# A change to a kernel

A Trainium2 kernel in raw Bass for eight cores. Each change is traced through the code before it is run; then its result is given, and at the end why.

## The inputs

From the reference program:

~~~python
D_MODEL = 1024
BATCH = 8
SEQ = 2048
DEPTH = 1
N_HEADS_A = 8
HEAD_DIM_A = 64
V_DIM_A = 2 * HEAD_DIM_A
QK_WIDTH = N_HEADS_A * 2 * HEAD_DIM_A
ATTN_WIDTH = N_HEADS_A * V_DIM_A
Q_BLOCK = 128
N_GROUPS_B = 8
CHUNK = 128
GMLP_WIDTH = 1024
GROUP_DIM_B = GMLP_WIDTH // N_GROUPS_B
N_BUCKETS = 32
MAX_DISTANCE = 128
D_FF = 2816
N_SUBLAYERS = 3
N_BRANCHES = 2
EPS = 1e-6
COL_Q = 0
COL_K = COL_Q + QK_WIDTH
COL_V = COL_K + QK_WIDTH
COL_U = COL_V + ATTN_WIDTH
COL_GV = COL_U + GMLP_WIDTH
COL_GATE = COL_GV + GMLP_WIDTH
IN_COLS = COL_GATE + N_BRANCHES * D_MODEL
kernel_name = "hybrid_diffattn_gmlp_macaron_adaln"
def setup_inputs(seed: int = 0) -> dict:
    key = jax.random.key(seed)
    ks = jax.random.split(key, 32)
    f32 = jnp.float32
    L, D = DEPTH, D_MODEL
    def nrm(k, shape, fan_in):
        return jax.random.normal(k, shape, f32) * (fan_in ** -0.5)
    def gain(k, shape):
        return 1.0 + 0.05 * jax.random.normal(k, shape, f32)
    return {
        "x": jax.random.normal(ks[0], (BATCH, SEQ, D), f32),
        "c": jax.random.normal(ks[1], (BATCH, D), f32),
        "w_ada": nrm(ks[2], (L, D, N_SUBLAYERS * 3 * D), D) * 0.5,
        "b_ada": 0.02 * jax.random.normal(ks[3], (L, N_SUBLAYERS * 3 * D), f32),
        "w_ffn1_gate": nrm(ks[4], (L, D, D_FF), D),
        "w_ffn1_up": nrm(ks[5], (L, D, D_FF), D),
        "w_ffn1_down": nrm(ks[6], (L, D_FF, D), D_FF),
        "w_in": nrm(ks[7], (L, D, IN_COLS), D),
        "q_norm_g": gain(ks[8], (L, HEAD_DIM_A)),
        "k_norm_g": gain(ks[9], (L, HEAD_DIM_A)),
        "lam_q1": 0.1 * jax.random.normal(ks[10], (L, HEAD_DIM_A), f32),
        "lam_k1": 0.1 * jax.random.normal(ks[11], (L, HEAD_DIM_A), f32),
        "lam_q2": 0.1 * jax.random.normal(ks[12], (L, HEAD_DIM_A), f32),
        "lam_k2": 0.1 * jax.random.normal(ks[13], (L, HEAD_DIM_A), f32),
        "subln_g": gain(ks[14], (L, V_DIM_A)),
        "rel_bias_table": 0.5 * jax.random.normal(ks[15], (N_BUCKETS, N_HEADS_A), f32),
        "gmlp_ln_g": gain(ks[16], (L, GMLP_WIDTH)),
        "gmlp_ln_b": 0.02 * jax.random.normal(ks[17], (L, GMLP_WIDTH), f32),
        "w_spatial": nrm(ks[18], (L, N_GROUPS_B, CHUNK, CHUNK), CHUNK),
        "b_spatial": 1.0 + 0.05 * jax.random.normal(ks[19], (L, N_GROUPS_B, CHUNK), f32),
        "w_a_proj": nrm(ks[20], (L, ATTN_WIDTH, D), ATTN_WIDTH),
        "w_b_proj": nrm(ks[21], (L, GMLP_WIDTH, D), GMLP_WIDTH),
        "w_o": nrm(ks[22], (L, D, D), D),
        "w_ffn2_gate": nrm(ks[23], (L, D, D_FF), D),
        "w_ffn2_up": nrm(ks[24], (L, D, D_FF), D),
        "w_ffn2_down": nrm(ks[25], (L, D_FF, D), D_FF),
    }
~~~

## The kernel

This version passes the check below. Parts that the changes do not touch are left out, as marked.

~~~python
import math
import numpy as np
from contextlib import ExitStack
import concourse.bass as bass
import concourse.mybir as mybir
from concourse.bass_utils import run_bass_kernel_spmd
F32 = mybir.dt.float32
BF16 = mybir.dt.bfloat16
U8 = mybir.dt.uint8
AF = mybir.ActivationFunctionType
ALU = mybir.AluOpType
D = 1024
S = 2048
DFF = 2816
NCH = 8
NT = 4
TB = 512
H = 8
EPS = 1e-6
COL_Q, COL_K, COL_V, COL_U, COL_GV, COL_GATE = 0, 1024, 2048, 3072, 4096, 5120
SLOT = 6144
NSLOT = 3
NFG = 11
LAM_INIT = 0.8 - 0.6 * math.exp(-0.3 * 0)
A_BADA = 0
A_GQ = 72
A_GK = 73
A_GSUB = 74
A_LAM = 75
A_ID = A_LAM + 256
A_GSB = A_ID + 128
NA = A_GSB + 128
B_TRI = 0
B_WST = 128
B_LNG = B_WST + 1024
B_LNB = B_LNG + 8
B_BS = B_LNB + 8
NB = B_BS + 1024
def _pk(W, c0, c1):
    n = c1 - c0
    return np.ascontiguousarray(W[:, c0:c1].reshape(8, 128, n).transpose(1, 0, 2).reshape(128, 8 * n))
Q_PLAN = {3: [("u", 0), ("b", 0), ("att", 0), ("att", 2), ("att", 4), ("att", 6), ("a", 2)],
# ... lines 43 to 45 left out
def slice_list():
    order = [("ada", k) for k in range(18)] + [("ffn1", g) for g in range(NFG)]
    order += [(k, i) for k in ("u", "gv") for i in range(2)] + [("b", i) for i in range(4)]
    order += [("att", h) for h in range(H)] + [("a", i) for i in range(4)] + [("wo", i) for i in range(2)]
    return order + [("ffn2", g) for g in range(NFG)]
def slice_size(kind):
    return {"ada": 4096, "ffn1": 6144, "ffn2": 6144, "att": 3072}.get(kind, 4096)
# ... lines 53 to 83 left out
        parts.append(a.astype(np.float32, copy=False))
    return np.ascontiguousarray(np.concatenate(parts, axis=1))
def rel_bucket_np(n):
    n = np.asarray(n)
    max_exact = 16
    nf = np.maximum(n, 1).astype(np.float32)
    large = max_exact + (np.log(nf / np.float32(max_exact)) / np.float32(math.log(128 / max_exact))
                         * np.float32(32 - max_exact)).astype(np.int32)
    large = np.minimum(large, 31)
    return np.where(n < max_exact, n, large)
def build_consts(inp):
    cA = np.zeros((128, NA), np.float32)
    cA[:, A_BADA:A_BADA + 72] = inp["b_ada"][0].reshape(72, 128).T
    cA[:, A_GQ] = np.tile(inp["q_norm_g"][0], 2)
    cA[:, A_GK] = np.tile(inp["k_norm_g"][0], 2)
# ... lines 99 to 118 left out
def slice_offsets():
    offs, o = {}, 0
    for key in slice_list():
        offs[key] = o
        o += slice_size(key[0])
    return offs, o
Q_ORDER = (7, 0, 6, 1, 5, 2, 4, 3)
UNITS = (("q", 3), ("k", 0), ("k", 1), ("k", 2), ("k", 3), ("q", 0), ("q", 2), ("q", 1))
UNIT_RANK = {("q", 3): 1, ("q", 0): 2, ("q", 2): 3, ("q", 1): 4, ("k", 0): 1, ("k", 1): 2, ("k", 2): 3, ("k", 3): 4}
MM_TURNS = (0, 8, 9, 16, 18, 24, 27, 32)
NRM_TURNS = (3, 11, 12, 19, 21, 27, 30, 35)
V_TURNS = (4, 14, 22, 29)
T0 = -20
LAG_T = 6
def attention_steps():
    return [(h, Qb, jp) for h in range(H) for Qb in Q_ORDER for jp in range(Qb + 1)]
def attention_fill():
    fill = {}
    for u in range(8):
        fill.setdefault(T0 + 2 * u, []).append(("mm", 0, u))
        fill.setdefault(T0 + 2 * u + 3, []).append(("nrm", 0, u))
    for u in range(4):
        fill.setdefault(T0 + 1 + 4 * u, []).append(("v", 0, u))
    for h in range(1, H):
        for kind, turns in (("mm", MM_TURNS), ("nrm", NRM_TURNS), ("v", V_TURNS)):
            for u, t in enumerate(turns):
                fill.setdefault(36 * (h - 1) + t, []).append((kind, h, u))
    return fill
def ring_table(order, banks):
    bank, before = {}, {}
    for n, key in enumerate(order):
        bank[key] = banks[n % len(banks)]
        before[key] = order[n - len(banks)] if n >= len(banks) else None
    return bank, before
def ffn1_steps():
    out = [("sq", 0), ("sum", 0), ("rs", 0), ("sq", 1), ("sum", 1), ("rs", 1)]
    out += [("ada", k) for k in range(4)] + [("nt", 0), ("G", 0, 0), ("G", 0, 1), ("nt", 1)]
    out += [("sq", 2), ("sum", 2), ("rs", 2), ("G", 1, 0), ("G", 1, 1), ("nt", 2)]
    out += [("sq", 3), ("sum", 3), ("rs", 3), ("G", 2, 0), ("G", 2, 1), ("nt", 3), ("G", 3, 0), ("G", 3, 1)]
    out += [("ada", 4), ("ada", 5)]
    halves = [("D", i, p) for i in range(44) for p in range(2)]
    at = 0
    def down():
        nonlocal at
        key = halves[at]
        out.append(key)
        at += 1
        i, p = key[1:]
        if p == 1 and 7 <= i <= 40 and (i - 7) % 3 == 0:
            out.append(("ada", 6 + (i - 7) // 3))
        if p == 1 and i >= 40:
            if i > 40:
                out.append(("sum", 4 + i - 41))
                out.append(("rs", 4 + i - 41))
            if i > 41:
                out.append(("mod", 4 + i - 42))
            if i < 43:
                out.append(("sq", 4 + i - 40))
    down()
    down()
    for i in range(4, 44):
        out.append(("G", i, 0))
        down()
        if i < 8:
            down()
        out.append(("G", i, 1))
        down()
    while at < 88:
        down()
    return out
def ffn2_steps():
    out = [("mod", 9), ("G", 0, 0), ("sqh", 11, 0), ("G", 0, 1), ("sqh", 11, 1)]
    for i in range(44):
        for p in range(2):
            if i < 43:
                out.append(("G", i + 1, p))
            out.append(("D", i, p))
            if (i, p) == (0, 1):
                out += [("sum", 11), ("rs", 11), ("mod", 10)]
            if (i, p) == (1, 0):
                out.append(("mod", 11))
    return out
def ffn_banks(steps):
    ring = []
    for key in steps:
        if key[0] == "D":
            ring += [("down", key[1], 4 * key[2] + d) for d in range(4)]
        elif key[0] in ("sum", "ada"):
            ring.append(key)
    return ring_table(ring, (4, 5, 6, 7))
# ... lines 209 to 216 left out
        for half in range(2):
# ... lines 218 to 241 left out
def last_steps(NS):
    out = []
    for n in range(8):
        out.append(("turn", NS + n))
        if n % 2 == 0:
            out.append(("ag", n // 2))
    for n in range(32):
        out.append(("ay", n))
        if n + 4 < 32:
            out.append(("ag", n + 4))
    return out
def build_program():
    nc = bass.Bass("TRN2", target_bir_lowering=False)
    offs, WTOT = slice_offsets()
    steps = attention_steps()
    NS = len(steps)
# ... lines 258 to 267 left out
    F_STEPS = (ffn1_steps(), ffn2_steps())
    G_STEPS = gmlp_steps()
    A_STEPS = last_steps(NS)
# ... lines 271 to 277 left out
    xT_d = nc.dram_tensor("xT", [D, S], F32, kind="ExternalInput").ap()
    cv_d = nc.dram_tensor("cv", [128, 8], F32, kind="ExternalInput").ap()
    cA_d = nc.dram_tensor("cA", [128, NA], F32, kind="ExternalInput").ap()
    cB_d = nc.dram_tensor("cB", [128, NB], F32, kind="ExternalInput").ap()
    cC_d = nc.dram_tensor("cC", [32, 264], F32, kind="ExternalInput").ap()
    wb_d = nc.dram_tensor("wblob", [128, WTOT], F32, kind="ExternalInput").ap()
    out_d = nc.dram_tensor("outT", [D, S], F32, kind="ExternalOutput").ap()
    scr_h = nc.dram_tensor("ebscr", [8, 384], BF16, kind="Internal")
    xs_d = nc.dram_tensor("xspill", [NT, 128, 8 * TB], F32, kind="Internal").ap()
    xT_v = xT_d.rearrange("(c p) t -> p c t", p=128)
    out_v = out_d.rearrange("(c p) t -> p c t", p=128)
    with ExitStack() as st:
        def sem(name):
            return st.enter_context(nc.semaphore(name))
        ARENA = 212000
        arena = st.enter_context(nc.sbuf_tensor("arena", [128, ARENA], U8))
        psum = st.enter_context(nc.psum_tensor("psum", [128, 8, 512], F32))
        def view(off, dtype, n):
            nb = n * (4 if dtype == F32 else 2)
            assert off % 4 == 0 and off + nb <= ARENA, (off, nb)
            return arena[:, off:off + nb].bitcast(dtype)
        class Room:
            def __init__(self, at, end):
                self.at, self.end = at, end
            def take(self, dtype, n):
                v = view(self.at, dtype, n)
                self.at += ((n * (4 if dtype == F32 else 2) + 3) // 4) * 4
                assert self.at <= self.end, (self.at, self.end)
                return v
        X_OFF, H_OFF, W_OFF = 0, 65536, 98304
        C_OFF = W_OFF + 36864
        P_OFF = C_OFF + 9216
        U_OFF = P_OFF + 32768
        xb = [view(X_OFF + T * 16384, F32, 8 * TB).rearrange("p (c t) -> p c t", c=8) for T in range(NT)]
        hb = [view(H_OFF + T * 8192, BF16, 8 * TB).rearrange("p (c t) -> p c t", c=8) for T in range(NT)]
        def h_tok(kc, t0, n):
            return hb[t0 // TB][:, kc, t0 % TB:t0 % TB + n]
        fslot = [view(W_OFF + i * 12288, BF16, 6144) for i in range(3)]
        qslot = [view(W_OFF + i * 8192, BF16, 4096) for i in range(4)]
        ada_w = [view((H_OFF if k < 4 else P_OFF) + 8192 * (k % 4), BF16, 4096) for k in range(18)]
# ... lines 318 to 342 left out
            def __init__(self, at):
                r = Room(at, at + 32768)
                self.sq = [r.take(BF16, TB) for _ in range(8)]
                self.tmp = [r.take(F32, TB) for _ in range(2)]
                self.rs = [r.take(F32, TB) for _ in range(4)]
                self.sg = [r.take(F32, TB) for _ in range(2)]
                self.hid = [r.take(BF16, 2 * TB).rearrange("p (j t) -> p j t", j=2) for _ in range(4)]
        fr = [FfnRoom(U_OFF), FfnRoom(P_OFF)]
        norm_room = [fr[0], fr[0], fr[1]]
        norm_sh = [modT[:, 0:8], modT[:, 24:32], modT[:, 48:56]]
        norm_sc = [der[:, 0:8], der[:, 16:24], der[:, 24:32]]
# ... lines 354 to 356 left out
        mbuf = view(U_OFF, BF16, 8 * S).rearrange("p (c t) -> p c t", c=8)
        tbr = [view(U_OFF + 32768, F32, TB), view(W_OFF + 32768, F32, TB), view(W_OFF + 34816, F32, TB)]
        room = Room(X_OFF, X_OFF + 32768)
        cBs = room.take(F32, NB)
        wTm = room.take(BF16, 1024).rearrange("p (g t) -> p g t", g=8)
        gfb = [room.take(F32, 1024) for _ in range(2)]
        vnb = [room.take(BF16, 1024) for _ in range(3)]
        tmpb = [room.take(F32, TB) for _ in range(2)]
        stb = [room.take(F32, 18) for _ in range(3)]
        tri = cBs[:, B_TRI:B_TRI + 128]
# ... lines 367 to 373 left out
        VW = 130
# ... lines 375 to 380 left out
        rcb = [room.take(F32, 8) for _ in range(4)]
        ssb = [room.take(F32, 8) for _ in range(4)]
        junkb = [room.take(F32, 128) for _ in range(2)]
        qfb = [room.take(F32, TB) for _ in range(4)]
        room.at = max(room.at, X_OFF + 49152)
        psqb = [room.take(BF16, TB) for _ in range(3)]
        plrb = [room.take(F32, TB) for _ in range(3)]
        room = Room(X_OFF + 49152, H_OFF)
        tga = [room.take(F32, TB) for _ in range(4)]
        tya = [room.take(F32, TB) for _ in range(2)]
        s_const = sem("const_loaded")
        s_x = [sem("x_loaded%d" % T) for T in range(NT)]
        s_adaw = [sem("ada_slot_loaded%d" % i) for i in range(4)]
        s_wf = [sem("ffn_slot_loaded%d" % i) for i in range(3)]
        s_wd0 = sem("first_down_loaded")
        s_wq = [sem("slot_loaded%d" % i) for i in range(4)]
        s_set = sem("constants_set")
        s_lam = sem("lambda_steps")
        s_lexp = sem("lambda_exps")
        s_silc = sem("silu_of_c")
        s_ebm = sem("bias_row_mm")
        s_ebx = sem("bias_row_exp")
        s_ebw = sem("bias_row_stored")
        s_eb = sem("bias_tile_loaded")
        s_ada = sem("ada_mm")
        s_mod = sem("mod_added")
        s_der = sem("mod_derived")
        s_sq = sem("norm_squares")
        s_sum = sem("norm_sums")
        s_ln = sem("norm_logs")
        s_rs = sem("norm_rs")
        s_nt = sem("first_norm_scaled")
        s_h1 = sem("first_h_written")
        s_nx = sem("norm_scaled")
        s_h = sem("h_written")
        s_gate = [sem("gate_mm%d" % f) for f in range(2)]
        s_up = [sem("up_mm%d" % f) for f in range(2)]
# ... lines 418 to 420 left out
        s_res = [sem("residual%d" % f) for f in range(2)]
        s_xs = [sem("x_parked%d" % T) for T in range(NT)]
        s_xr = [sem("x_back%d" % T) for T in range(NT)]
        s_cB = sem("gmlp_consts_loaded")
        s_wm = sem("spatial_masked")
# ... lines 426 to 477 left out
        def q_loaded(key):
            slot, n = q_place[key]
            return s_wq[slot], 16 * (n + 1)
        def q_slot(key):
            return qslot[q_place[key][0]]
        def f_slot(f, g):
            return (g + 2 * f) % 3
        def f_loaded(f, g):
            return s_wf[f_slot(f, g)], 16 * ((0, (4, 4, 3)[f_slot(f, g)])[f] + g // 3 + 1)
        def w8(ap, n):
            return ap.rearrange("p (k n) -> p k n", k=n)
        def qk_done(n):
            h, u = divmod(n, 8)
            what, T = UNITS[u]
            return (s_qn if what == "q" else s_kn), 4 * h + UNIT_RANK[UNITS[u]]
        def sp_program(sp):
            sp.dma_start(out=cA[:], in_=cA_d).then_inc(s_const, 16)
            sp.dma_start(out=cvs[:], in_=cv_d).then_inc(s_const, 16)
            sp.dma_start(out=cC[0:32, :], in_=cC_d).then_inc(s_const, 16)
            for T in range(NT):
                if T == 2:
                    sp.wait_ge(s_adaw[3], 16)
                sp.dma_start(out=xb[T], in_=xT_v[:, :, T * TB:(T + 1) * TB]).then_inc(s_x[T], 16)
            sp.wait_ge(s_ebx, 1)
            sp.dma_start(out=scr_h.ap(), in_=ebrow[0:8, :]).then_inc(s_ebw, 16)
            sp.wait_ge(s_ebw, 16)
            for k in range(128):
                sp.dma_start(out=EB2[k:k + 1, :, :],
                             in_=bass.AP(scr_h, 127 - k, [[0, 1], [384, 8], [1, 256]])).then_inc(s_eb, 16)
            for T in range(NT):
                sp.wait_ge(s_res[0], 8 * (40 + T) + 8)
                sp.dma_start(out=xs_d[T], in_=view(X_OFF + T * 16384, F32, 8 * TB)).then_inc(s_xs[T], 16)
            sp.wait_ge(s_nx, 16)
            sp.wait_ge(s_sq, 48)
            sp.wait_ge(s_xs[0], 16)
            sp.wait_ge(s_xs[1], 16)
            sp.dma_start(out=cBs[:], in_=cB_d).then_inc(s_cB, 16)
            sp.wait_ge(s_a, 64)
            for T in range(NT):
                sp.wait_ge(s_xs[T], 16)
                if T == 3:
                    sp.wait_ge(s_m, 32)
                sp.dma_start(out=view(X_OFF + T * 16384, F32, 8 * TB), in_=xs_d[T]).then_inc(s_xr[T], 16)
            for T in range(NT):
                for d in range(NCH):
                    sp.wait_ge(s_res[1], 8 * (40 + T) + d + 1)
                    sp.dma_start(out=out_v[:, d, T * TB:(T + 1) * TB], in_=xb[T][:, d, :]).then_inc(s_out, 16)
            sp.wait_ge(s_out, 16 * 32)
        def pool_ada(pool, k):
            if k >= 8:
                pool.wait_ge(s_ada, k - 3)
            pool.dma_start(out=ada_w[k][:], in_=wb_d[:, offs[("ada", k)]:offs[("ada", k)] + 4096]).then_inc(s_adaw[k % 4], 16)
        def pool_ffn(pool, f, g):
            o = offs[(("ffn1", "ffn2")[f], g)]
            sl, sm = fslot[f_slot(f, g)], s_wf[f_slot(f, g)]
            if (f, g) == (0, 0):
                pool.dma_start(out=sl[:, 0:4096], in_=wb_d[:, o:o + 4096]).then_inc(sm, 16)
                return
            if g >= 3:
                pool.wait_ge(s_down[f], 32 * (g - 2))
            pool.dma_start(out=sl[:], in_=wb_d[:, o:o + 6144]).then_inc(sm, 16)
        def pool_q(pool, key):
            n = slice_size(key[0])
            pool.dma_start(out=q_slot(key)[:, 0:n], in_=wb_d[:, offs[key]:offs[key] + n]).then_inc(q_loaded(key)[0], 16)
        def pool_norm(pool, N):
            k, T = divmod(N, 4)
            ro = norm_room[k]
            pool.wait_ge(s_rs, N + 1)
            for c in range(NCH):
                n = 8 * (N - 4) + c
                if n >= 2:
                    pool.wait_ge(s_h, n - 1)
                pool.tensor_tensor(ro.tmp[n % 2][:], xb[T][:, c, :], ro.rs[N % 4][:], ALU.mult).then_inc(s_nx, 1)
        def pool_ln(pool, tt):
            sta = stb[tt % 3]
            if tt >= 3:
                pool.wait_ge(s_vn, tt - 2)
            pool.wait_ge(s_lr, tt + 1)
            pool.tensor_scalar(sta[:, 16:17], sta[:, 12:13], sta[:, 15:16], -1.0, ALU.mult, ALU.mult).then_inc(s_lb, 1)
        def pool_turn(pool, t):
            for kind, h, u in fill.get(t - 2, []):
                if kind == "nrm" and UNITS[u][0] == "k":
                    n = 8 * h + u
                    T = UNITS[u][1]
                    pool.wait_ge(s_plr, n + 1)
                    if h >= 2:
                        pool.wait_ge(s_S, 36 * (h - 1))
                    pool.tensor_tensor(kTs[h % 2][:, T * TB:(T + 1) * TB], qfb[n % 4][:], plrb[n % 3][:],
                                       ALU.mult).then_inc(s_kn, 1)
            for kind, h, u in fill.get(t, []):
                if kind == "mm":
                    n = 8 * h + u
                    pool.wait_ge(s_qf, n + 1)
                    if n >= 3:
                        pool.wait_ge(s_pst, n - 2)
                    pool.tensor_tensor(psqb[n % 3][:], qfb[n % 4][:], qfb[n % 4][:], ALU.mult).then_inc(s_psq, 1)
            if t - 2 in block_of:
                q = block_of[t - 2]
                pool.wait_ge(s_od, 2 * q + 2)
                pool.tensor_tensor(ogb[q % 3][:], odb[q % 3][:], gsb2, ALU.mult).then_inc(s_og, 1)
            if t - 4 in block_of:
                q = block_of[t - 4]
                rs = ssb[q % 4][:, 4:6]
                pool.wait_ge(s_or, q + 1)
                pool.wait_ge(s_og, q + 1)
                if q >= 4:
                    pool.wait_ge(s_tr, q - 3)
                pool.tensor_tensor(onb[q % 4][:], ogb[q % 3][:],
                                   bass.AP(rs.tensor, rs.offset, [list(rs.ap[0]), [1, 2], [0, 128]]),
                                   ALU.mult).then_inc(s_on, 1)
            if t >= 0 and t % 36 == 0 and 2 <= t // 36 + 2 < H:
                h = t // 36 + 2
                pool.wait_ge(s_vm, 4 * (h - 1))
                pool.wait_ge(s_qkm, 8 * (h - 1))
                pool_q(pool, ("att", h))
            if t == 2:
                pool_q(pool, ("a", 0))
                pool_q(pool, ("a", 1))
            if t == 216:
                pool.wait_ge(s_vm, 28)
                pool.wait_ge(s_qkm, 56)
                pool_q(pool, ("a", 2))
            if t == 252:
                pool.wait_ge(s_vm, 32)
                pool.wait_ge(s_qkm, 64)
                pool_q(pool, ("a", 3))
        def pool_program(pool):
            for k in range(4):
                pool_ada(pool, k)
            pool_ffn(pool, 0, 0)
            pool.wait_ge(s_x[2], 16)
            o = offs[("ffn1", 0)]
            pool.dma_start(out=fslot[0][:, 4096:6144], in_=wb_d[:, o + 4096:o + 6144]).then_inc(s_wd0, 16)
            pool_ada(pool, 4)
            pool_ada(pool, 5)
            pool_ffn(pool, 0, 1)
            pool_ada(pool, 6)
            pool_ffn(pool, 0, 2)
            pool_ada(pool, 7)
            for g in range(3, NFG):
                pool_ffn(pool, 0, g)
                pool_ada(pool, g + 5)
            pool_ada(pool, 16)
            pool_ada(pool, 17)
            pool.wait_ge(s_down[0], 32 * 9)
            pool_q(pool, ("u", 0))
            pool.wait_ge(s_down[0], 32 * 10)
            pool_q(pool, ("u", 1))
            pool_norm(pool, 4)
            pool_norm(pool, 5)
            pool.wait_ge(s_down[0], 32 * 11)
            pool_q(pool, ("gv", 0))
            pool_q(pool, ("gv", 1))
            pool_norm(pool, 6)
            for key in G_STEPS:
                if key[0] == "rs":
                    pool_norm(pool, 7)
                elif key[0] == "gv" and key[2] == 1:
                    pool_ln(pool, key[1])
                    if key[1] == 11:
# ... lines 638 to 680 left out
        def pe_norm(pe, N, bank):
            ro = norm_room[N // 4]
            for c in range(NCH):
                pe.wait_ge(s_sq, 8 * N + c + 1)
                mm = pe.matmul(psum[:, bank, :], ones_b[:], ro.sq[c][:], start=(c == 0), stop=(c == NCH - 1))
            mm.then_inc(s_sum, 1)
        def pe_ring_free(pe, f, key):
            old = fbefore[f][key]
            if old is None:
                if f == 0:
                    pe.wait_ge(s_ebx, 1)
                else:
                    pe.wait_ge(s_xo, 32)
            elif old[0] == "down":
                pe.wait_ge(s_res[f], 8 * old[1] + old[2] + 1)
            elif old[0] == "ada":
                pe.wait_ge(s_mod, old[1] + 1)
            else:
                pe.wait_ge(s_ln, old[1] + 1)
        def pe_ada(pe, k):
            key = ("ada", k)
            w = w8(ada_w[k][:], 8)
            bank = fbank[0][key]
            pe.wait_ge(s_adaw[k % 4], 16 * (k // 4 + 1))
            if k == 0:
                pe.wait_ge(s_silc, 1)
            pe_ring_free(pe, 0, key)
            for sub in range(4):
                for kc in range(NCH):
                    mm = pe.matmul(psum[:, bank, sub:sub + 1], w[:, kc, sub * 128:(sub + 1) * 128],
                                   sc_bf[:, kc:kc + 1], start=(kc == 0), stop=(kc == NCH - 1))
            mm.then_inc(s_ada, 1)
        def pe_gate_up(pe, f, i, j):
            g, T = divmod(i, 4)
            sl = fslot[f_slot(f, g)]
            wg, wu = w8(sl[:, 0:2048], 8), w8(sl[:, 2048:4096], 8)
            if T == 0 and j == 0:
                pe.wait_ge(*f_loaded(f, g))
            if g == 0 and j == 0:
                if f == 0:
                    pe.wait_ge(s_h1, 8 * (T + 1))
                else:
                    pe.wait_ge(s_h, 32 + 8 * (T + 1))
            if i > 0:
                pe.wait_ge(s_silu[f], 2 * (i - 1) + j + 1)
            elif f == 1:
                pe.wait_ge(s_tg, 32)
                pe.wait_ge(s_ln, 11)
            for kc in range(NCH):
                mm = pe.matmul(psum[:, j, :], wg[:, kc, j * 128:(j + 1) * 128], hb[T][:, kc, :],
                               start=(kc == 0), stop=(kc == NCH - 1))
            mm.then_inc(s_gate[f], 1)
            if i > 0:
                pe.wait_ge(s_hid[f], 2 * (i - 1) + j + 1)
            for kc in range(NCH):
                mm = pe.matmul(psum[:, 2 + j, :], wu[:, kc, j * 128:(j + 1) * 128], hb[T][:, kc, :],
                               start=(kc == 0), stop=(kc == NCH - 1))
            mm.then_inc(s_up[f], 1)
        def pe_down(pe, f, i, part):
            wd = w8(fslot[f_slot(f, i // 4)][:, 4096:6144], 2)
            hid = fr[f].hid[i % 4]
            if (f, i, part) == (0, 0, 0):
# ... lines 743 to 751 left out
        def pe_ffn(pe, f):
            for key in F_STEPS[f]:
                if key[0] == "sum":
                    pe_ring_free(pe, f, key)
                    pe_norm(pe, key[1], fbank[f][key])
                elif key[0] == "ada":
                    pe_ada(pe, key[1])
                elif key[0] == "G":
                    pe_gate_up(pe, f, key[1], key[2])
                elif key[0] == "D":
                    pe_down(pe, f, key[1], key[2])
        def pe_u(pe, n):
# ... lines 764 to 768 left out
            if c == 0:
                pe.wait_ge(s_h, 8 * (T + 1))
            if n >= 2:
                pe.wait_ge(s_u, n - 1)
# ... lines 773 to 777 left out
            mm.then_inc(s_um, 1)
        def pe_gv(pe, tt, half):
            n = 2 * tt + half
            key = ("gv", half)
# ... lines 782 to 784 left out
            if tt % 4 == 0:
                pe.wait_ge(s_h, 8 * (tt // 4 + 1))
            if n >= 2:
                pe.wait_ge(s_gv, n - 1)
# ... lines 789 to 856 left out
        def pe_pbank_free(pe, key):
            old = pbefore[key]
            if old is None:
                return
            if old[0] == "mm":
                pe.wait_ge(s_qf, 8 * old[1] + old[2] + 1)
            elif old[0] == "nrm":
                pe.wait_ge(s_pln, 8 * old[1] + old[2] + 1)
            elif old[0] == "v":
                pe.wait_ge(s_v, 4 * old[1] + old[2] + 1)
            else:
                pe.wait_ge(s_a, old[1] + 1)
# ... lines 869 to 988 left out
        def pe_out(pe):
            for n in range(32):
# ... lines 991 to 1000 left out
                for kc in range(NCH):
                    mm = pe.matmul(psum[:, 4 + n % 4, :], w[:, kc, (d % 4) * 128:(d % 4 + 1) * 128],
                                   mbuf[:, kc, T * TB:(T + 1) * TB], start=(kc == 0), stop=(kc == NCH - 1))
                mm.then_inc(s_o, 1)
                if d == 7 and T > 0:
                    pe.wait_ge(s_tg, 32)
                    pe.wait_ge(s_ln, 7 + T)
                    pe_norm(pe, 7 + T, 0)
        def pe_program(pe):
            pe.wait_ge(s_const, 48)
            pe.matmul(psum[0:8, 7, 0:256], cC[0:32, 0:8], cC[0:32, 8:264], start=True, stop=True).then_inc(s_ebm, 1)
            pe.wait_ge(s_set, 3)
            pe_ffn(pe, 0)
            pe_gmlp(pe)
            for t in range(NS):
                pe_turn(pe, t)
            pe_last(pe)
            pe_out(pe)
            pe_ffn(pe, 1)
        def act_squares(act, N, cs):
            k, T = divmod(N, 4)
            ro = norm_room[k]
            if cs[0] == 0:
                if k == 0:
                    act.wait_ge(s_x[T], 16)
                elif k == 1:
                    act.wait_ge(s_res[0], 8 * (40 + T) + 8)
                else:
                    act.wait_ge(s_xo, 8 * T + 8)
                    if T == 0:
                        act.wait_ge(s_ya, 32)
                if N > 0:
                    act.wait_ge(s_sum, N)
            for c in cs:
                act.activation(ro.sq[c][:], xb[T][:, c, :], AF.Square).then_inc(s_sq, 1)
        def act_rs(act, N, bank):
            ro = norm_room[N // 4]
            rs = ro.rs[N % 4]
            act.wait_ge(s_sum, N + 1)
            if 4 <= N < 8:
                act.wait_ge(s_nt, 8 * (N - 3))
            act.activation(rs[:], psum[:, bank, :], AF.Ln, bias=EPS, scale=1.0 / D).then_inc(s_ln, 1)
            act.wait_ge(s_ln, N + 1)
            act.activation(rs[:], rs[:], AF.Exp, scale=-0.5).then_inc(s_rs, 1)
        def act_h(act, T):
            ro, sh = norm_room[0], norm_sh[0]
            act.wait_ge(s_der, 1)
            act.wait_ge(s_ada, 4)
            for c in range(NCH):
                n = 8 * T + c
                act.wait_ge(s_nt, n + 1)
                act.activation(hb[T][:, c, :], ro.tmp[n % 2][:], AF.Identity, bias=sh[:, c:c + 1]).then_inc(s_h1, 1)
        def act_ffn(act, f):
            for key in F_STEPS[f]:
                if key[0] == "sq":
                    act_squares(act, key[1], range(8))
                elif key[0] == "sqh":
                    act_squares(act, key[1], range(4 * key[2], 4 * key[2] + 4))
                elif key[0] == "rs":
                    act_rs(act, key[1], fbank[f][("sum", key[1])])
                elif key[0] == "nt":
                    act_h(act, key[1])
                elif key[0] == "G":
                    n = 2 * key[1] + key[2]
                    act.wait_ge(s_gate[f], n + 1)
                    if n >= 2:
                        act.wait_ge(s_hid[f], n - 1)
                    act.activation(fr[f].sg[key[2]][:], psum[:, key[2], :], AF.Silu).then_inc(s_silu[f], 1)
        def act_gmlp(act):
            act.wait_ge(s_ada, 18)
            for key in G_STEPS:
                if key[0] == "u":
                    n = key[1]
                    T, c = divmod(n, 8)
                    act.wait_ge(s_um, n + 1)
                    act.activation(gu[:, c, T * TB:(T + 1) * TB], psum[:, n % 2, :], AF.Gelu).then_inc(s_u, 1)
                elif key[0] == "sq7":
                    act_squares(act, 7, range(key[1], key[1] + 1))
                elif key[0] == "rs":
                    act_rs(act, 7, 6)
                elif key[0] == "gv":
                    tt, half = key[1:]
                    n = 2 * tt + half
                    act.wait_ge(s_gvm, n + 1)
                    if tt == 0:
                        act.wait_ge(s_cB, 16)
                    if half == 0 and tt >= 2:
                        act.wait_ge(s_vn, tt - 1)
                        act.wait_ge(s_ba, tt - 1)
                    act.activation(gfb[tt % 2][:, half * 512:(half + 1) * 512], psum[:, 4 + half, :],
                                   AF.Gelu).then_inc(s_gv, 1)
                elif key[0] == "nv":
# ... lines 1093 to 1160 left out
        def act_out(act):
            for T in range(NT):
                if T > 0:
                    act_rs(act, 7 + T, 0)
                if T < 3:
                    act_squares(act, 8 + T, range(8))
# ... lines 1167 to 1181 left out
        def dve_mod(dve, k):
            dve.wait_ge(s_ada, k + 1)
            dve.tensor_tensor(modT[:, 4 * k:4 * k + 4], psum[:, fbank[0][("ada", k)], 0:4],
                              cA[:, A_BADA + 4 * k:A_BADA + 4 * k + 4], ALU.add).then_inc(s_mod, 1)
            if k == 3:
                dve.wait_ge(s_mod, 4)
                dve.tensor_scalar(der[:, 0:8], modT[:, 8:16], 1.0, None, ALU.add).then_inc(s_der, 1)
            elif k == 5:
                dve.wait_ge(s_mod, 6)
                dve.tensor_scalar(der[:, 8:16], modT[:, 16:24], 0.5, None, ALU.mult).then_inc(s_der, 1)
            elif k == 11:
                dve.wait_ge(s_mod, 12)
                dve.tensor_scalar(der[:, 16:24], modT[:, 32:40], 1.0, None, ALU.add).then_inc(s_der, 1)
                dve.tensor_scalar(der[:, 40:48], modT[:, 40:48], 0.5, None, ALU.mult).then_inc(s_der, 1)
            elif k == 17:
                dve.wait_ge(s_mod, 18)
                dve.tensor_scalar(der[:, 24:32], modT[:, 56:64], 1.0, None, ALU.add).then_inc(s_der, 1)
                dve.tensor_scalar(der[:, 32:40], modT[:, 64:72], 0.5, None, ALU.mult).then_inc(s_der, 1)
        def dve_first_norm(dve, T):
            ro, sc = norm_room[0], norm_sc[0]
            dve.wait_ge(s_rs, T + 1)
            dve.wait_ge(s_der, 1)
            for c in range(NCH):
                n = 8 * T + c
                if n >= 2:
                    dve.wait_ge(s_h1, n - 1)
                dve.scalar_tensor_tensor(ro.tmp[n % 2][:], xb[T][:, c, :], sc[:, c:c + 1], ro.rs[T][:],
                                         ALU.mult, ALU.mult).then_inc(s_nt, 1)
        def dve_norm(dve, N):
            k, T = divmod(N, 4)
            ro, sc, sh = norm_room[k], norm_sc[k], norm_sh[k]
            dve.wait_ge(s_der, (1, 3, 5)[k])
            if k == 1:
                dve.wait_ge(s_up[0], 2 * (40 + T) + 2)
            else:
                dve.wait_ge(s_ga, 32)
            for c in range(NCH):
                n = 8 * (N - 4) + c
                dve.wait_ge(s_nx, n + 1)
                dve.tensor_scalar(hb[T][:, c, :], ro.tmp[n % 2][:], sc[:, c:c + 1], sh[:, c:c + 1],
                                  ALU.mult, ALU.add).then_inc(s_h, 1)
        def dve_hid(dve, f, i, j):
            ro = fr[f]
            n = 2 * i + j
            dve.wait_ge(s_silu[f], n + 1)
            dve.wait_ge(s_up[f], n + 1)
            if f == 0 and n == 0:
                dve.wait_ge(s_ebw, 16)
            if i >= 4 and j == 0:
                dve.wait_ge(s_down[f], 8 * (i - 3))
            dve.tensor_tensor(ro.hid[i % 4][:, j, :], ro.sg[j][:], psum[:, 2 + j, :], ALU.mult).then_inc(s_hid[f], 1)
        def dve_residual(dve, f, i, part):
            T = i % 4
            if f == 0 and i < 4 and part == 0:
                dve.wait_ge(s_x[T], 16)
                dve.wait_ge(s_der, 2)
            for d in range(4 * part, 4 * part + 4):
                dve.wait_ge(s_down[f], 8 * i + d + 1)
                if i >= 4 and d == 0:
                    dve.wait_ge(s_res[f], 8 * (i - 3))
                dve.scalar_tensor_tensor(xb[T][:, d, :], psum[:, fbank[f][("down", i, d)], :], ffn_hg[f][:, d:d + 1],
                                         xb[T][:, d, :], ALU.mult, ALU.add).then_inc(s_res[f], 1)
        def dve_ffn(dve, f):
            for key in F_STEPS[f]:
                if key[0] == "ada":
                    dve_mod(dve, key[1])
                elif key[0] == "nt":
                    dve_first_norm(dve, key[1])
                elif key[0] == "mod":
                    dve_norm(dve, key[1])
                elif key[0] == "G":
                    dve_hid(dve, f, key[1], key[2])
                elif key[0] == "D":
                    dve_residual(dve, f, key[1], key[2])
        def dve_spatial(dve, tt):
            for fi in range(2):
                n = 2 * tt + fi
                dve.wait_ge(s_f, n + 1)
                if n >= 2:
                    dve.wait_ge(s_gu, n - 1)
                for gg in range(4):
                    g = 4 * fi + gg
                    dve.scalar_tensor_tensor(tmpb[fi][:, gg * 128:(gg + 1) * 128],
                                             psum[:, 6 + fi, gg * 128:(gg + 1) * 128], lng_c[:, g:g + 1],
                                             bs_bc[:, g * 128:(g + 1) * 128], ALU.mult, ALU.add).then_inc(s_fs, 1)
                dve.wait_ge(s_fs, 4 * (n + 1))
                dve.wait_ge(s_u, 8 * (tt // 4) + 8)
                part = gu[:, 4 * fi:4 * fi + 4, tt * 128:(tt + 1) * 128]
                dve.tensor_tensor(part, part, tmpb[fi][:].rearrange("p (g t) -> p g t", g=4),
                                  ALU.mult).then_inc(s_gu, 1)
        def dve_gmlp(dve):
            for key in G_STEPS:
                if key[0] == "mod":
                    dve_norm(dve, key[1])
                elif key[0] == "mask":
                    dve.wait_ge(s_cB, 16)
                    for g in range(8):
                        dve.tensor_tensor(wTm[:, g, :], wst[:, g, :], tri, ALU.mult).then_inc(s_wm, 1)
                elif key[0] == "bsm":
                    for half in range(2):
                        dve.wait_ge(s_bsm, half + 1)
                        for gg in range(4):
                            g = 4 * half + gg
                            part = bs_bc[:, g * 128:(g + 1) * 128]
                            dve.scalar_tensor_tensor(part, psum[:, 6 + half, gg * 128:(gg + 1) * 128],
                                                     lnb_c[:, g:g + 1], part, ALU.mult, ALU.add).then_inc(s_bg, 1)
                    dve.wait_ge(s_bg, 8)
                elif key[0] == "gv":
                    tt, half = key[1:]
                    sta = stb[tt % 3]
                    dve.wait_ge(s_gv, 2 * tt + half + 1)
                    if half == 0 and tt >= 3:
                        dve.wait_ge(s_vn, tt - 2)
                    dve.bn_stats(sta[:, half * 6:(half + 1) * 6],
                                 gfb[tt % 2][:, half * 512:(half + 1) * 512]).then_inc(s_bn, 1)
                    if half == 1:
                        dve.wait_ge(s_bn, 2 * tt + 2)
# ... lines 1299 to 1301 left out
                elif key[0] == "b":
# ... lines 1303 to 1306 left out
                    if n == 0:
                        dve.wait_ge(s_sum, 8)
                        dve.wait_ge(s_down[0], 352)
                    dve.scalar_tensor_tensor(mbuf[:, 2 * i + dd, T * TB:(T + 1) * TB], tbr[n % 3][:], 1.0,
                                             psum[:, n % 2, :], ALU.add, ALU.mult).then_inc(s_mb, 1)
                elif key[0] == "turn":
                    if key[1] == T0:
# ... lines 1314 to 1322 left out
        def dve_bias(dve, s):
            h, Qb, jp = steps[s]
            if Qb - jp > 1:
                return
            dve.wait_ge(s_E, s + 1)
            for c0, w0, wd in ((0, 0, 256), (256, 0, 128)) if jp == Qb else ((256, 128, 128),):
                a = EB2[:, h, w0:w0 + wd]
                bias = bass.AP(a.tensor, a.offset, [list(a.ap[0]), [0, 2], list(a.ap[1])])
                part = Eb[s % 4][:, :, c0:c0 + wd]
                dve.tensor_tensor(part, part, bias, ALU.mult).then_inc(s_fix, 1)
        def dve_block(dve, q):
            rc = rcb[q % 4]
            dve.reciprocal(rc[:, 0:4].rearrange("p (s m) -> p s m", s=2),
                           psum[:, 4:6, 128:258:129]).then_inc(s_rc, 1)
            dve.wait_ge(s_rc, q + 1)
            dve.tensor_scalar(rc[:, 4:6], rc[:, 1:4:2], neg_lam, None, ALU.mult).then_inc(s_rn, 1)
            dve.wait_ge(s_rn, q + 1)
            for sub in range(2):
                n = 2 * q + sub
                dve.tensor_scalar(tb_[n % 4][:], psum[:, 4 + sub, 129:257], rc[:, 4 + sub:5 + sub], None,
                                  ALU.mult).then_inc(s_t2, 1)
            if q >= 3:
                dve.wait_ge(s_og, q - 2)
            for sub in range(2):
                n = 2 * q + sub
                dve.wait_ge(s_t2, n + 1)
                dve.scalar_tensor_tensor(odb[q % 3][:, sub, :], psum[:, 4 + sub, 0:128],
                                         rc[:, 2 * sub:2 * sub + 1], tb_[n % 4][:],
                                         ALU.mult, ALU.add).then_inc(s_od, 1)
        def dve_turn(dve, t):
            if 0 <= t + 1 < NS:
# ... lines 1354 to 1368 left out
            for kind, h, u in fill.get(t - 2, []):
                if kind == "nrm" and UNITS[u][0] == "q":
                    n = 8 * h + u
                    T = UNITS[u][1]
# ... lines 1373 to 1375 left out
                    dve.scalar_tensor_tensor(qTs[h % 2][:, T * TB:(T + 1) * TB], qfb[n % 4][:], gqk[:, 0:1],
                                             plrb[n % 3][:], ALU.mult, ALU.mult).then_inc(s_qn, 1)
            for key in fill.get(t, []):
                kind, h, u = key
# ... lines 1380 to 1399 left out
        def dve_last(dve):
            for key in A_STEPS:
                if key[0] == "turn":
                    dve_turn(dve, key[1])
                elif key[0] == "ay":
# ... lines 1405 to 1411 left out
                    dve.scalar_tensor_tensor(tya[n % 2][:], tga[n % 4][:], 1.0, psum[:, 4 + n % 2, :],
                                             ALU.add, ALU.mult).then_inc(s_my, 1)
                    dve.wait_ge(s_my, n + 1)
                    dve.tensor_tensor(part, tya[n % 2][:], part, ALU.add).then_inc(s_m, 1)
        def dve_out(dve):
            for n in range(32):
                T, d = divmod(n, 8)
                dve.wait_ge(s_o, n + 1)
                if d == 0:
                    dve.wait_ge(s_xr[T], 16)
                dve.scalar_tensor_tensor(xb[T][:, d, :], psum[:, 4 + n % 4, :], g1h[:, d:d + 1], xb[T][:, d, :],
                                         ALU.mult, ALU.add).then_inc(s_xo, 1)
                if n == 23:
                    dve_norm(dve, 8)
        def dve_program(dve):
# ... lines 1427 to 1435 left out
            dve.tensor_scalar(gsb[:], cA[:, A_GSB:A_GSB + 128], 1.0 - LAM_INIT, None, ALU.mult)
            dve.tensor_tensor(lamtmp[:, 0:64], lv[:, 0:64], lv[:, 64:128], ALU.mult).then_inc(s_lam, 1)
            dve.tensor_tensor(lamtmp[:, 64:128], lv[:, 128:192], lv[:, 192:256], ALU.mult).then_inc(s_lam, 1)
            dve.wait_ge(s_lam, 2)
            dve.reduce_sum(lamw[:, 0:1], lamtmp[:, 0:64], mybir.AxisListType.X).then_inc(s_lam, 1)
# ... lines 1441 to 1459 left out
_CACHE = {}
# ... lines 1461 to 1477 left out
~~~

## The check

Each version is built for the chip and then run in the instruction-level simulator with its race detector on. The run must end, and the outputs must be finite and agree with the reference within bounds. A version can fail by a data race, a semaphore race, a deadlock, NaN or inf, wrong values, a read of memory that it has not written, or a refusal by the build. The simulator fills memory that was never written with NaN and refuses most reads of bytes that still belong to an earlier tile.

## Change 1, to the kernel above

~~~diff
--- before.py
+++ after.py
@@ -151,10 +151,17 @@
         before[key] = order[n - len(banks)] if n >= len(banks) else None
     return bank, before
 def ffn1_steps():
-    out = [("sq", 0), ("sum", 0), ("rs", 0), ("sq", 1), ("sum", 1), ("rs", 1)]
-    out += [("ada", k) for k in range(4)] + [("nt", 0), ("G", 0, 0), ("G", 0, 1), ("nt", 1)]
-    out += [("sq", 2), ("sum", 2), ("rs", 2), ("G", 1, 0), ("G", 1, 1), ("nt", 2)]
-    out += [("sq", 3), ("sum", 3), ("rs", 3), ("G", 2, 0), ("G", 2, 1), ("nt", 3), ("G", 3, 0), ("G", 3, 1)]
+    out = []
+    for N in range(3):
+        out += [("sq", N), ("sum", N), ("rs", N)]
+    out += [("ada", k) for k in range(4)] + [("nt", 0, 0), ("nt", 0, 1)]
+    for T in range(4):
+        for p in range(2):
+            if T < 3:
+                out.append(("nt", T + 1, p))
+            out.append(("G", T, p))
+        if T == 1:
+            out += [("sq3", 3), ("sum", 3), ("rs", 3)]
     out += [("ada", 4), ("ada", 5)]
     halves = [("D", i, p) for i in range(44) for p in range(2)]
     at = 0
@@ -390,7 +397,7 @@
         tya = [room.take(F32, TB) for _ in range(2)]
         s_const = sem("const_loaded")
         s_x = [sem("x_loaded%d" % T) for T in range(NT)]
-        s_adaw = [sem("ada_slot_loaded%d" % i) for i in range(4)]
+        s_adaw = [sem("ada_slot_loaded%d" % i) for i in range(8)]
         s_wf = [sem("ffn_slot_loaded%d" % i) for i in range(3)]
         s_wd0 = sem("first_down_loaded")
         s_wq = [sem("slot_loaded%d" % i) for i in range(4)]
@@ -494,13 +501,10 @@
             sp.dma_start(out=cA[:], in_=cA_d).then_inc(s_const, 16)
             sp.dma_start(out=cvs[:], in_=cv_d).then_inc(s_const, 16)
             sp.dma_start(out=cC[0:32, :], in_=cC_d).then_inc(s_const, 16)
-            for T in range(NT):
-                if T == 2:
-                    sp.wait_ge(s_adaw[3], 16)
-                sp.dma_start(out=xb[T], in_=xT_v[:, :, T * TB:(T + 1) * TB]).then_inc(s_x[T], 16)
             sp.wait_ge(s_ebx, 1)
             sp.dma_start(out=scr_h.ap(), in_=ebrow[0:8, :]).then_inc(s_ebw, 16)
             sp.wait_ge(s_ebw, 16)
+            sp.wait_ge(s_adaw[5], 16)
             for k in range(128):
                 sp.dma_start(out=EB2[k:k + 1, :, :],
                              in_=bass.AP(scr_h, 127 - k, [[0, 1], [384, 8], [1, 256]])).then_inc(s_eb, 16)
@@ -523,10 +527,17 @@
                     sp.wait_ge(s_res[1], 8 * (40 + T) + d + 1)
                     sp.dma_start(out=out_v[:, d, T * TB:(T + 1) * TB], in_=xb[T][:, d, :]).then_inc(s_out, 16)
             sp.wait_ge(s_out, 16 * 32)
+        def pool_x(pool, T):
+            pool.dma_start(out=xb[T], in_=xT_v[:, :, T * TB:(T + 1) * TB]).then_inc(s_x[T], 16)
+        def pool_squares(pool, T):
+            pool.wait_ge(s_x[T], 16)
+            pool.wait_ge(s_sum, T)
+            for c in range(NCH):
+                pool.tensor_tensor(norm_room[0].sq[c][:], xb[T][:, c, :], xb[T][:, c, :], ALU.mult).then_inc(s_sq, 1)
         def pool_ada(pool, k):
             if k >= 8:
                 pool.wait_ge(s_ada, k - 3)
-            pool.dma_start(out=ada_w[k][:], in_=wb_d[:, offs[("ada", k)]:offs[("ada", k)] + 4096]).then_inc(s_adaw[k % 4], 16)
+            pool.dma_start(out=ada_w[k][:], in_=wb_d[:, offs[("ada", k)]:offs[("ada", k)] + 4096]).then_inc(s_adaw[k % 8], 16)
         def pool_ffn(pool, f, g):
             o = offs[(("ffn1", "ffn2")[f], g)]
             sl, sm = fslot[f_slot(f, g)], s_wf[f_slot(f, g)]
@@ -602,10 +613,12 @@
                 pool.wait_ge(s_qkm, 64)
                 pool_q(pool, ("a", 3))
         def pool_program(pool):
+            for T in range(3):
+                pool_x(pool, T)
             for k in range(4):
                 pool_ada(pool, k)
             pool_ffn(pool, 0, 0)
-            pool.wait_ge(s_x[2], 16)
+            pool_x(pool, 3)
             o = offs[("ffn1", 0)]
             pool.dma_start(out=fslot[0][:, 4096:6144], in_=wb_d[:, o + 4096:o + 6144]).then_inc(s_wd0, 16)
             pool_ada(pool, 4)
@@ -614,6 +627,7 @@
             pool_ada(pool, 6)
             pool_ffn(pool, 0, 2)
             pool_ada(pool, 7)
+            pool_squares(pool, 3)
             for g in range(3, NFG):
                 pool_ffn(pool, 0, g)
                 pool_ada(pool, g + 5)
@@ -701,7 +715,7 @@
             key = ("ada", k)
             w = w8(ada_w[k][:], 8)
             bank = fbank[0][key]
-            pe.wait_ge(s_adaw[k % 4], 16 * (k // 4 + 1))
+            pe.wait_ge(s_adaw[k % 8], 16 * (k // 8 + 1))
             if k == 0:
                 pe.wait_ge(s_silc, 1)
             pe_ring_free(pe, 0, key)
@@ -716,17 +730,16 @@
             wg, wu = w8(sl[:, 0:2048], 8), w8(sl[:, 2048:4096], 8)
             if T == 0 and j == 0:
                 pe.wait_ge(*f_loaded(f, g))
-            if g == 0 and j == 0:
-                if f == 0:
-                    pe.wait_ge(s_h1, 8 * (T + 1))
-                else:
-                    pe.wait_ge(s_h, 32 + 8 * (T + 1))
+            if f == 1 and g == 0 and j == 0:
+                pe.wait_ge(s_h, 32 + 8 * (T + 1))
             if i > 0:
                 pe.wait_ge(s_silu[f], 2 * (i - 1) + j + 1)
             elif f == 1:
                 pe.wait_ge(s_tg, 32)
                 pe.wait_ge(s_ln, 11)
             for kc in range(NCH):
+                if f == 0 and g == 0 and j == 0:
+                    pe.wait_ge(s_h1, 8 * T + kc + 1)
                 mm = pe.matmul(psum[:, j, :], wg[:, kc, j * 128:(j + 1) * 128], hb[T][:, kc, :],
                                start=(kc == 0), stop=(kc == NCH - 1))
             mm.then_inc(s_gate[f], 1)
@@ -1042,11 +1055,11 @@
             act.activation(rs[:], psum[:, bank, :], AF.Ln, bias=EPS, scale=1.0 / D).then_inc(s_ln, 1)
             act.wait_ge(s_ln, N + 1)
             act.activation(rs[:], rs[:], AF.Exp, scale=-0.5).then_inc(s_rs, 1)
-        def act_h(act, T):
+        def act_h(act, T, half):
             ro, sh = norm_room[0], norm_sh[0]
             act.wait_ge(s_der, 1)
             act.wait_ge(s_ada, 4)
-            for c in range(NCH):
+            for c in range(4 * half, 4 * half + 4):
                 n = 8 * T + c
                 act.wait_ge(s_nt, n + 1)
                 act.activation(hb[T][:, c, :], ro.tmp[n % 2][:], AF.Identity, bias=sh[:, c:c + 1]).then_inc(s_h1, 1)
@@ -1059,7 +1072,7 @@
                 elif key[0] == "rs":
                     act_rs(act, key[1], fbank[f][("sum", key[1])])
                 elif key[0] == "nt":
-                    act_h(act, key[1])
+                    act_h(act, key[1], key[2])
                 elif key[0] == "G":
                     n = 2 * key[1] + key[2]
                     act.wait_ge(s_gate[f], n + 1)
@@ -1197,11 +1210,11 @@
                 dve.wait_ge(s_mod, 18)
                 dve.tensor_scalar(der[:, 24:32], modT[:, 56:64], 1.0, None, ALU.add).then_inc(s_der, 1)
                 dve.tensor_scalar(der[:, 32:40], modT[:, 64:72], 0.5, None, ALU.mult).then_inc(s_der, 1)
-        def dve_first_norm(dve, T):
+        def dve_first_norm(dve, T, half):
             ro, sc = norm_room[0], norm_sc[0]
             dve.wait_ge(s_rs, T + 1)
             dve.wait_ge(s_der, 1)
-            for c in range(NCH):
+            for c in range(4 * half, 4 * half + 4):
                 n = 8 * T + c
                 if n >= 2:
                     dve.wait_ge(s_h1, n - 1)
@@ -1246,7 +1259,7 @@
                 if key[0] == "ada":
                     dve_mod(dve, key[1])
                 elif key[0] == "nt":
-                    dve_first_norm(dve, key[1])
+                    dve_first_norm(dve, key[1], key[2])
                 elif key[0] == "mod":
                     dve_norm(dve, key[1])
                 elif key[0] == "G":
~~~

### Trace

1. The hunks in order.
 - `ffn1_steps`: sums 0, 1, 2 first, then ada 0-3; "nt" gains a half index; norm 3 gets the key "sq3". The ring order over banks 4-7 changes.
 - `s_adaw`: 8 semaphores instead of 4.
 - `sp_program`: the x loads and `sp.wait_ge(s_adaw[3], 16)` leave; `sp.wait_ge(s_adaw[5], 16)` comes before the EB2 loads.
 - `pool_x` and `pool_squares` are new: xb, `sq`, `s_x`, `s_sum`, `s_sq`.
 - `pool_ada` and `pe_ada`: index k % 8, count 16*(k//8+1).
 - `pool_program`: x 0-2 first, x 3 after FFN slice 0; the wait on `s_x[2]` leaves; squares 3 after ada 7.
 - `pe_gate_up`: one `s_h1` wait per kc when f, g and j are 0.
 - `act_h` and `dve_first_norm`: half loops over c.

2. The ada semaphores. Loads 0-7 have no wait, so several are in flight. Each has its own semaphore, as the Trainium skill's DMA page asks of in-flight buffers. Load 8 increments `s_adaw[0]` after `s_ada >= 5`, so PE has passed its wait of 16 there and consumed ada 4, whose bytes at P_OFF load 8 replaces. Load 13 goes to index 5 after `s_ada >= 10`. Load 17 (index 1) waits for 14, and PE wants 16*(17//8+1) = 48: loads 1, 9, 17. Load 9 had to land before ada 9 ran, so 48 has one meaning.
 SP's `s_adaw[5] >= 16`: load 13 starts only after load 5 has fully landed, so 16 means load 5. Pool issues load 5 with no wait before it.

3. The removed waits. `pool.wait_ge(s_x[2], 16)` stood before the late third of fslot[0] and ada 4-7. Did it protect bytes? It reported only a DMA's landing in xb[2], behind SP's wait on ada 3; no compute reader stood behind it. The third still has `s_wd0`. Ada 4-7 write P_OFF; the layout lines 318-342 are left out, but the lost wait ordered no other printed access to that region. PE's read of the constants waits `s_const >= 48` and does not rest on SP's order of constants before x.

4. The x loads. `s_x[T]` is incremented once per T. Readers: ACT squares 0-2 wait `s_x[T]`; Pool squares 3 wait `s_x[3]`; `dve_residual` waits it too. `dve_first_norm(3)` reads xb[3] behind `s_rs >= 4`, which follows sum 3, which follows the Pool squares, which followed `s_x[3]`. A plain fp32 copy from GpSimd is legal.

5. Who makes `s_sq`? ACT adds 8 each for N = 0, 1, 2, giving 24. Pool waits `s_sum >= 3`, reached after PE consumed all 24, then adds 25 to 32. ACT's next squares are N = 4 with `act.wait_ge(s_sum, N)`, i.e. 4, which needs `s_sq >= 32`. The increments never interleave. The same waits order the sq buffers: Pool overwrites sq after sum 2 has read it, and ACT overwrites it after sum 3. In `pe_norm`, N = 3 waits 25 to 32. Both Pool inputs are SBUF fp32 and the output is SBUF bf16, so no PSUM is touched.
 The key "sq3" matches no branch in `act_ffn`, `pe_ffn` or `dve_ffn`, so nobody squares twice.

6. The ring: sum0→4, sum1→5, sum2→6, ada0→7, ada1→4, ada2→5, ada3→6, sum3→7, ada4→4, ada5→5, then down(0,0..3)→6, 7, 4, 5.
 Bank 7 held the bias row matmul; ada0 has `old None` and waits `s_ebx >= 1`. ada1 waits `s_ln >= 1`, ada2 2, ada3 3: the Ln reads of the sums are finished. sum3 waits `s_mod >= 1`, after DVE read ada0. ada4 and ada5 wait `s_mod` 2 and 3. down(0,0) waits `s_mod >= 4`, down(0,1) `s_ln >= 4`, down(0,2) `s_mod >= 5`, down(0,3) `s_mod >= 6`. `fbank` is looked up everywhere by key, so ACT and DVE read the matching banks.

7. Deadlock at the opening. PE: sums 0-2 need ACT squares, which need `s_x` 0-2 and `s_sum`. PE sum 0 waits `s_ebx`, whose ACT line is left out, but ACT's position before `act_ffn` is unchanged. SP now reaches its `s_ebx` wait without x, so nothing hangs on it. ada0 waits `s_silc`; `act_ffn` does not make it, so its ACT line lies outside the reordered stretch.
 ACT and DVE then run nt(0,0), nt(0,1) in step: at n = 2 DVE waits `s_h1 >= 1`, ACT waits `s_nt >= 3`.

8. The middle. ACT and DVE both run nt10, G00, nt11, G01, nt20, G10, nt21, G11, rs3 (ACT), nt30, G20, nt31, G21, G30, G31. PE runs G00 G01 G10 G11 sum3 G20 G21 G30 G31.
 Could PE's G10 wait on a half that ACT reaches only after G10? It needs `s_h1` 9 to 16. nt10 and nt11 are ahead of G01 on ACT; before them stands only silu G00, needing gate 1. DVE's hid 0 between nt10 and nt11 needs silu 1, up 1 and `s_ebw`; PE issues up 0 with no dependence on h of T = 1. So G10 proceeds, then waits `s_silu >= 1` and `s_hid >= 1`.
 G20 needs `s_h1 >= 24`: nt21 sits before silu G11, which needs gate 4, issued earlier. sum3 needs Pool squares; Pool needs only `s_x[3]` and `s_sum >= 3`, before its first `s_down` wait at g = 3. rs3 comes before nt30, where DVE waits `s_rs >= 4`. G30 needs 32, from nt31, behind silu G20 and hid(2,0). No cycle.

9. The kc waits: 8*T+kc+1 covers exactly hb[T][:, kc]. For kc = 7 the value is 8*(T+1), and in-order PE waits cover the up matmul and j = 1. A group with waits inside it holds bank j alone, so accumulation is intact.
 hb bytes hold ada 0-3 first; `act.wait_ge(s_ada, 4)` remains in both halves.

10. The tmp and rs reuse. tmp[n % 2] keeps its `s_h1 >= n-1` wait across halves, since n runs 0 to 31 in order on both engines. In `act_rs`, N = 4 waits `s_nt >= 8`, the full T = 0 count, as before. Residual writes to xb[3] follow DVE's own `s_rs >= 4`, which is behind the Pool reads; residual writes to xb[0-2] follow ACT squares by `s_rs`. Pool's later `pool_norm(4)` writes tmp after `s_rs >= 5`, and ACT did every `act_h` before that.

11. Weighing: the riskiest new access is Pool writing sq for N = 3 between two ACT writers; `pool.wait_ge(s_sum, T)` on one side and ACT's `s_sum >= 4` on the other close it. The 8 ada semaphores keep each in-flight load distinct once the old throttle is gone. The left-out layout leaves a small doubt. A pass is forecast.

Verdict before the run: it passes the check (chance of passing: 88 in 100).

### Result

The version passed the check. It also gave the right result on a Trainium2 chip.

## Why change 1 passed

A near version failed with a semaphore race:

~~~text
SemaphoreRace: PE (I-100) waits for semaphore $105 ada_slot_loaded0 >= 16, which can be met by Pool (I-23643) (incremented it to 16) and also by Pool (I-23650) (incremented it to 32): on hardware the wait may pass after either.
~~~

From that version to this one:

~~~diff
--- before.py
+++ after.py
@@ -398,5 +398,5 @@
         s_const = sem("const_loaded")
         s_x = [sem("x_loaded%d" % T) for T in range(NT)]
-        s_adaw = [sem("ada_slot_loaded%d" % i) for i in range(4)]
+        s_adaw = [sem("ada_slot_loaded%d" % i) for i in range(8)]
         s_wf = [sem("ffn_slot_loaded%d" % i) for i in range(3)]
         s_wd0 = sem("first_down_loaded")
@@ -505,5 +505,5 @@
             sp.dma_start(out=scr_h.ap(), in_=ebrow[0:8, :]).then_inc(s_ebw, 16)
             sp.wait_ge(s_ebw, 16)
-            sp.wait_ge(s_adaw[1], 32)
+            sp.wait_ge(s_adaw[5], 16)
             for k in range(128):
                 sp.dma_start(out=EB2[k:k + 1, :, :],
@@ -538,5 +538,5 @@
             if k >= 8:
                 pool.wait_ge(s_ada, k - 3)
-            pool.dma_start(out=ada_w[k][:], in_=wb_d[:, offs[("ada", k)]:offs[("ada", k)] + 4096]).then_inc(s_adaw[k % 4], 16)
+            pool.dma_start(out=ada_w[k][:], in_=wb_d[:, offs[("ada", k)]:offs[("ada", k)] + 4096]).then_inc(s_adaw[k % 8], 16)
         def pool_ffn(pool, f, g):
             o = offs[(("ffn1", "ffn2")[f], g)]
@@ -716,5 +716,5 @@
             w = w8(ada_w[k][:], 8)
             bank = fbank[0][key]
-            pe.wait_ge(s_adaw[k % 4], 16 * (k // 4 + 1))
+            pe.wait_ge(s_adaw[k % 8], 16 * (k // 8 + 1))
             if k == 0:
                 pe.wait_ge(s_silc, 1)
~~~

The easiest place to break is the weight loads for ada 0 to 7. `pool_ada` waits only `if k >= 8`, so the first eight loads have no wait of their own. In the old kernel `pool.wait_ge(s_x[2], 16)`, behind SP's `sp.wait_ge(s_adaw[3], 16)`, kept loads 4 to 7 after load 3; the change removes both.

With four semaphores, loads 0 and 4 would then share `ada_slot_loaded0` while both are in flight. The message shows this: PE's wait for 16 can be met by the Pool increment to 16 or by the one to 32. The lines that differ are the `range(8)` list, `k % 8` in `pool_ada`, `16 * (k // 8 + 1)` in `pe_ada`, and SP's `s_adaw[5]`.

With eight, the next load on a semaphore is k + 8, and it waits `s_ada >= k + 5`. PE increments `s_ada` in order, so it has already passed its wait for load k. For k = 0 that is load 8 behind `s_ada >= 5`. SP's count of 16 on `s_adaw[5]` can only be load 5, since load 13 starts after ada 5 has run.

The message shows the fault, and the Trainium skill's DMA page states the rule: one semaphore per in-flight slot.

The trace in hindsight. The forecast was right. Step 2 decided it: loads 0 to 7 are unthrottled, each has its own semaphore, and loads 8, 13 and 17 are ordered behind PE's earlier waits; recounted, these values hold.

Step 3 is incomplete, though not false about bytes, where it says the removed wait "reported only a DMA's landing in xb[2], behind SP's wait on ada 3". That wait also ordered loads 4 to 7 after load 3, hence the ada semaphore counts; the fact appears only in step 11's "old throttle".

Step 8 has G10 proceed and only then wait `s_silu >= 1`; in `pe_gate_up` that wait stands before the kc loop, and only the `s_hid` wait comes after the gate matmuls. Silu G00 needs only gate 1, so the conclusion stands.

Steps 3 and 7 partly rested on left-out lines: the layout, and the ACT lines for `s_ebx` and `s_silc`. The pass settles both doubts for the simulator, and the right result on the chip agrees with it.

To carry over. When a change removes a wait in front of DMA loads that take turns on a few semaphores, count how many loads on one semaphore can now be in flight, and check that each load a wait does not count is ordered after that wait or after the loads it counts.
